# A change to a kernel

A Trainium2 kernel in Tile for eight cores. Each change is traced through the code before it is run; then its result is given, and at the end why.

## The inputs

From the reference program:

~~~python
D_MODEL = 1024
BATCH = 1
SEQ = 1024
DEPTH = 2
HEAD_DIM = 64
Q_HEADS = 8
KV_HEADS = 2
GROUP = Q_HEADS // KV_HEADS
ATTN_WIDTH = Q_HEADS * HEAD_DIM
KV_WIDTH = KV_HEADS * HEAD_DIM
WINDOW = 128
BLOCK = 128
POOL_WIDTH = D_MODEL - ATTN_WIDTH
POOL_WINDOWS = (2, 4, 8, 16)
POOL_GROUPS = len(POOL_WINDOWS)
POOL_GC = POOL_WIDTH // POOL_GROUPS
EVEN_IN = ATTN_WIDTH + 2 * KV_WIDTH + ATTN_WIDTH + POOL_WIDTH + POOL_WIDTH
EVEN_MIX = ATTN_WIDTH + POOL_WIDTH
CONV_WIDTH = D_MODEL
CONV_K = 31
ODD_IN = 3 * CONV_WIDTH
EPS = 1e-6
NEG = -1e30
N_EVEN = (DEPTH + 1) // 2
N_ODD = DEPTH // 2
DEPTH_2 = 1
N_META = 16
D_MIX = D_MODEL
D_ATTN = D_MIX // 2
N_ATTN_HEADS = D_ATTN // HEAD_DIM
D_CONV = D_MIX - D_ATTN
N_CONV_GROUPS = D_CONV // HEAD_DIM
CONV_WIDTH_2 = 3
D_FF = 4 * D_MODEL
Q_BLOCK = 128
EPS_2 = 1e-5
NEG_INF = -1e30
D_IN_PROJ = 3 * D_ATTN + N_ATTN_HEADS + 3 * D_CONV
_drawn_inputs = setup_float32
def setup_float32(seed=0):
    out = dict(first_inputs(seed))
    for name, value in second_inputs(seed + 1).items():
        if name != "x":
            out[name + "_2"] = value
    return out
def setup_float32(seed=0):
    import zlib
    import numpy as np
    out = dict(_drawn_inputs(seed))
    spreads = {}
    factors = {'a_sinks': 3.003,
     'c_ln_b': 3.596,
     'norm_mix_g_2': 3.249,
     'out_norm_g_2': 40.784,
     'norm_mlp_g_2': 12.432,
     'final_norm_g_2': 19.163}
    for name, (base, spread) in spreads.items():
        noise = np.random.default_rng([zlib.crc32(name.encode()), seed]).standard_normal(out[name].shape)
        drawn = base * np.exp(spread * noise) if base else spread * noise
        out[name] = __import__('jax').numpy.asarray(drawn.astype(out[name].dtype))
    for name, factor in factors.items():
        out[name] = (out[name] * factor).astype(out[name].dtype)
    return out
def setup_inputs():
    return {k: jnp.asarray(v).astype(jnp.bfloat16) for k, v in setup_float32(0).items()}
~~~

## The kernel

This version passes the check below.

~~~python
from contextlib import ExitStack
import numpy as np
import ml_dtypes
from concourse import mybir
import concourse.bass as bass
BF = mybir.dt.bfloat16
F32 = mybir.dt.float32
AF = mybir.ActivationFunctionType
OP = mybir.AluOpType
AX = mybir.AxisListType
PE = mybir.EngineType.PE
SP = mybir.EngineType.SP
G8 = [list(range(8))]
NEG = -1e30
def input_shard_spec():
    return {}
def _consts():
    bf = ml_dtypes.bfloat16
    ident = np.eye(128, dtype=np.float32)
    q = np.arange(128)[:, None]
    j = np.arange(256)[None, :]
    dist = q + 128 - j
    base = np.where((dist >= 0) & (dist < 128), -dist, NEG).astype(np.float32)
    base0 = np.where(j < 128, NEG, base)
    tri = np.where(np.arange(128)[None, :] <= q, 0.0, NEG)
    blk = (np.arange(128)[:, None] // 64 == np.arange(128)[None, :] // 64) / 64.0
    i4 = (np.arange(128)[:, None] % 32 == np.arange(32)[None, :])
    le = (np.arange(128)[:, None] <= np.arange(128)[None, :])
    last = np.repeat((np.arange(128) == 127)[:, None], 128, axis=1)
    m9 = np.zeros((128, 1040))
    for b in range(9):
        m9[b, b * 128:(b + 1) * 128] = 1.0
    fixed = np.concatenate([ident, tri, blk, i4, le, last, m9], axis=1).astype(bf)
    percore = np.stack([base0] + [base] * 7).astype(bf)
    row = np.zeros((8, 4 * 128 + 2), dtype=np.float32)
    for c in range(8):
        t = c * 128 + np.arange(128)
        for g, w in enumerate((2, 4, 8, 16)):
            row[c, g * 128:(g + 1) * 128] = 1.0 / np.minimum(t + 1, w)
        row[c, 512] = 1.0 if c > 0 else 0.0
        row[c, 513] = 0.0 if c > 0 else 1.0
    return fixed, percore, row
def kernel(tc, ins, outs):
    nc = tc.nc
    pid = nc.partition_id()
    fixed_np, percore_np, row_np = _consts()
    fixed_d = nc.inline_tensor(fixed_np, name="fixed_tab")
    percore_d = nc.inline_tensor(percore_np, name="percore_tab")
    row_d = nc.inline_tensor(row_np, name="row_tab")
    with tc.sbuf_pool(name="wts", bufs=9) as wp, \
         tc.sbuf_pool(name="cst", bufs=1) as cp, \
         tc.sbuf_pool(name="keep", bufs=1) as keep_, ExitStack() as phase, \
         tc.psum_pool(name="ps", bufs=2) as pp, \
         tc.manual_schedule(engines={PE, SP}):
        cur = {}
        def after(d, p):
            tc.add_manual_dep(d.ins, p.ins.name, mybir.DependencyInfo(mybir.DependencyClass.NoSync, mybir.DependencyReason.DATA))
        pool_pow = []
        def chain(d, p):
            tc.add_manual_dep(d.ins, p.ins.name, mybir.DependencyInfo(mybir.DependencyClass.Sync, mybir.DependencyReason.DATA))
        def new_phase(name):
            phase.close()
            cur["p"] = phase.enter_context(tc.sbuf_pool(name=name, bufs=1, reuse_waits="tile"))
        new_phase("early")
        def act(shape, dt, name, bufs=1, tag=None):
            return cur["p"].tile(shape, dt, name=name, tag=tag or name, bufs=bufs)
        def keep(shape, dt, name, bufs=1, tag=None):
            return keep_.tile(shape, dt, name=name, tag=tag or name, bufs=bufs)
        def big(dt=F32, shape=None):
            return pp.tile(shape or [128, 1024], dt, name="big", tag="big", bufs=2)
        def mm(dt=F32, shape=None):
            return pp.tile(shape or [128, 512], dt, name="mm", tag="mm", bufs=2)
        def tp(shape=None, dt=BF):
            return pp.tile(shape or [128, 8, 128], dt, name="tp", tag="tp", bufs=2)
        last_w = []
        def wload(src, width=512, kt=8):
            t = wp.tile([128, kt, width], BF, name="w", tag="w")
            d = nc.sync.dma_start(out=t[:], in_=src)
            if len(last_w) >= 3:
                chain(d, last_w[-3])
            if hold:
                chain(d, hold.pop())
            last_w.append(d)
            return t
        hold = []
        def colchunk(name, c0, n=512):
            src = ins[name][0].rearrange("(k p) n -> p k n", p=128)
            return wload(src[:, :, c0:c0 + n], n)
        x_prev = cp.tile([128, 1024], BF, name="x_prev")
        x_own = cp.tile([128, 1024], BF, name="x_own")
        xin = ins["x"][0]
        nc.sync.dma_start(out=x_own[:], in_=xin[bass.ds(pid * 128, 128), :])
        pp_ = (pid + 7) % 8
        nc.sync.dma_start(out=x_prev[:], in_=xin[bass.ds(pp_ * 128, 128), :])
        fixed = cp.tile([128, 1712], BF, name="fixed")
        nc.scalar.dma_start(out=fixed[:, 0:416], in_=fixed_d[:, 0:416])
        ident = fixed[:, 0:128]
        tri = fixed[:, 128:256]
        blk1 = fixed[:, 256:384]
        i4 = fixed[:, 384:416]
        le_b = fixed[:, 416:544]
        last_b = fixed[:, 544:672]
        m9 = fixed[0:9, 672:1712]
        gb4 = cp.tile([128, 4, 1024], BF, name="gb4")
        def gload(i, src):
            nc.sync.dma_start(out=gb4[:, i], in_=src.partition_broadcast(128).rearrange("p o n -> p (o n)"))
        gload(0, ins["pre_norm"][0:1, :])
        w_kv = colchunk("a_w_in", 512, 256)
        dwv = cp.tile([124, 2, 128], BF, name="dwv")
        nc.scalar.dma_start(out=dwv[:], in_=ins["c_dw_w"][0].rearrange("t o (k p) -> (t o k) p", p=128).rearrange("(b r) p -> r b p", b=2))
        base = cp.tile([128, 256], BF, name="base")
        nc.scalar.dma_start(out=base[:], in_=percore_d[bass.ds(pid, 1)].rearrange("o p n -> (o p) n"))
        sinks = cp.tile([128, 8], BF, name="sinks")
        nc.scalar.dma_start(out=sinks[:], in_=ins["a_sinks"][0:1, :].partition_broadcast(128).rearrange("p o n -> p (o n)"))
        w_q = colchunk("a_w_in", 0)
        rowt = cp.tile([128, 514], F32, name="rowt")
        nc.sync.dma_start(out=rowt[:], in_=row_d[bass.ds(pid, 1), :].partition_broadcast(128).rearrange("p o n -> p (o n)"))
        flag = rowt[:, 512:513]
        nflag = rowt[:, 513:514]
        w_ga = colchunk("a_w_in", 768)
        w_u = colchunk("a_w_in", 1280)
        poolw = cp.tile([128, 4, 128], BF, name="poolw")
        nc.sync.dma_start(out=poolw[:], in_=ins["b_pool_w"][0].rearrange("g c d -> c g d"))
        vec = cp.tile([64, 128], BF, name="vec")
        r = 0
        off = {}
        def vrow(name, apx, n):
            nonlocal r
            off[name] = r
            nc.sync.dma_start(out=vec[r:r + n, :], in_=apx)
            r += n
        vrow("psc", ins["b_pool_scale"][0].rearrange("(k p) -> k p", p=128), 4)
        vrow("dwb", ins["c_dw_b"][0].rearrange("(k p) -> k p", p=128), 8)
        vrow("lng", ins["c_ln_g"][0].rearrange("(k p) -> k p", p=128), 8)
        vrow("lnb", ins["c_ln_b"][0].rearrange("(k p) -> k p", p=128), 8)
        vrow("ong", ins["out_norm_g_2"][0].rearrange("(k p) -> k p", p=128), 8)
        vrow("cw2", ins["conv_w_2"][0].rearrange("t (k p) -> (t k) p", p=128), 12)
        nvec = r
        w_gb = colchunk("a_w_in", 1792)
        gpost = cp.tile([128, 2, 1024], BF, name="gpost")
        nc.sync.dma_start(out=gpost[:], in_=ins["post_norm"][:, :].partition_broadcast(128))
        w_o = [colchunk("ab_w_out", 0), colchunk("ab_w_out", 512)]
        gload(1, ins["pre_norm"][1:2, :])
        w2src = ins["w_in_2"][0].rearrange("(k p) n -> p k n", p=128)
        meta = cp.tile([16, 1024], BF, name="meta")
        bf8 = cp.tile([128, 8], BF, name="bf8")
        bfm = cp.tile([16, 1], BF, name="bfm")
        nc.sync.dma_start(out=fixed[:, 416:1712], in_=fixed_d[:, 416:1712])
        wf = cp.tile([128, 8, 8], BF, name="wf")
        wkm = cp.tile([128, 8, 64], BF, name="wkm")
        wvm = cp.tile([128, 8, 64], BF, name="wvm")
        wfm = cp.tile([128, 8, 1], BF, name="wfm")
        gfin = cp.tile([128, 1024], BF, name="gfin")
        def late_loads():
            nc.sync.dma_start(out=bf8[:], in_=ins["b_f_2"][0:1, :].partition_broadcast(128).rearrange("p o n -> p (o n)"))
            nc.sync.dma_start(out=bfm[:], in_=ins["b_f_2"][0:1, bass.ds(pid, 1)].partition_broadcast(16).rearrange("p o n -> p (o n)"))
            nc.sync.dma_start(out=meta[:], in_=ins["meta_tokens_2"][:, :])
            gload(2, ins["norm_mix_g_2"][:, :])
            nc.sync.dma_start(out=wf[:], in_=w2src[:, :, 1536:1544])
            nc.sync.dma_start(out=wkm[:], in_=w2src[:, :, bass.ds(pid * 64 + 512, 64)])
            nc.sync.dma_start(out=wvm[:], in_=w2src[:, :, bass.ds(pid * 64 + 1024, 64)])
            nc.sync.dma_start(out=wfm[:], in_=w2src[:, :, bass.ds(pid + 1536, 1)])
            gload(3, ins["norm_mlp_g_2"][:, :])
            nc.sync.dma_start(out=gfin[:], in_=ins["final_norm_g_2"].rearrange("(o n) -> o n", o=1).partition_broadcast(128).rearrange("p o n -> p (o n)"))
        def pv(name, n):
            return vt[:, off[name]:off[name] + n]
        slid = cp.tile([128, 8, 128], BF, name="slid")
        for h in range(8):
            nc.vector.tensor_scalar(slid[:, h, :], ident, float(2.0 ** -(h + 1)), None, op0=OP.mult)
        ones = cp.tile([128, 128], BF, name="ones")
        nc.vector.memset(ones[:], 1.0)
        nsink = cp.tile([128, 8], F32, name="nsink")
        nc.vector.tensor_scalar(nsink[:], sinks[:], -1.0, None, op0=OP.mult)
        def bc(apx, n):
            return apx.unsqueeze(2).to_broadcast([apx.shape[0], apx.shape[1], n])
        mhalf = cp.tile([128, 1], F32, name="mhalf")
        nc.vector.memset(mhalf[:], -0.5)
        epst = cp.tile([128, 2], F32, name="epst")
        nc.vector.memset(epst[:, 0:1], 1e-5)
        nc.vector.memset(epst[:, 1:2], 64e-5)
        log_set = [False]
        def rsqrt(out, v, eps):
            n, w = v.shape
            if log_set[0]:
                e = epst[0:n, 0:1] if eps == 1e-5 else epst[0:n, 1:2]
                nc.scalar.activation(out, v, AF.Ln, bias=e)
                nc.scalar.activation(out, out, AF.Exp, scale=-0.5)
            else:
                assert w == 1
                nc.gpsimd.tensor_scalar(out, v, eps, None, op0=OP.add)
                nc.gpsimd.tensor_tensor(out, out, mhalf[0:n, :], op=OP.pow)
        def msq(halves, n, eps, nm):
            sq = keep([128, 1024], BF, "sqj")
            ss = keep([n, 2], F32, "ss_" + nm)
            for i, hx in enumerate(halves):
                nc.scalar.activation(sq[0:n, 512 * i:512 * i + 512], hx, AF.Square, scale=1.0 / 32, accum_out=ss[:, i:i + 1])
            rs = keep([n, 1], F32, "rs_" + nm)
            nc.vector.scalar_tensor_tensor(rs[:], ss[:, 0:1], eps, ss[:, 1:2], op0=OP.add, op1=OP.add)
            if log_set[0]:
                nc.scalar.activation(rs[:], rs[:], AF.Ln)
                nc.scalar.activation(rs[:], rs[:], AF.Exp, scale=-0.5)
            else:
                pool_pow.append(nc.gpsimd.tensor_tensor(rs[:], rs[:], mhalf[0:n, :], op=OP.pow))
            return rs
        def norm_T(halves, n, eps, g, dst, nm, lo=None):
            xg = keep([128, 2, 512], F32, "xg")
            for i, hx in enumerate(halves):
                nc.vector.tensor_tensor(xg[0:n, i], hx, g[0:n, 512 * i:512 * i + 512], op=OP.mult)
            rs = msq(halves, n, eps, nm)
            xn = keep([128, 2, 512], BF, "xn")
            nc.vector.tensor_scalar(xn[0:n, 0], xg[0:n, 0], rs[:], None, op0=OP.mult)
            nc.scalar.mul(xn[0:n, 1], xg[0:n, 1], rs[:])
            srcs = [(xn, dst)]
            if lo is not None:
                xl = keep([128, 2, 512], BF, "xl")
                for i in range(2):
                    nc.vector.scalar_tensor_tensor(xl[0:n, i], xg[0:n, i], rs[:], xn[0:n, i], op0=OP.mult, op1=OP.subtract)
                srcs.append((xl, lo))
            for sx, d in srcs:
                for i in range(2):
                    t = tp([128, 4, n])
                    for k in range(4):
                        nc.tensor.transpose(t[:, k, :], sx[0:n, i, k * 128:(k + 1) * 128], ident[0:n, 0:n])
                    if i == 0:
                        nc.vector.tensor_copy(d[:, 0:4], t[:])
                    else:
                        nc.scalar.copy(d[:, 4:8], t[:])
        def halves_of(t):
            return [t[:, 0:512], t[:, 512:1024]]
        def proj_T(out, w, c0, rhs, n, m=128):
            for k in range(8):
                nc.tensor.matmul(out, w[:, k, c0:c0 + m], rhs(k), start=(k == 0), stop=(k == 7))
        dp = tp([128, 2, 124])
        for b in range(2):
            nc.tensor.transpose(dp[:, b, :], dwv[:, b, :], ident[0:124, 0:124])
        dwt = cp.tile([128, 8, 32], BF, name="dwt")
        nc.vector.memset(dwt[:], 0.0)
        nc.vector.tensor_scalar(dwt[:, :, 0:31], dp[:].rearrange("p b r -> p (b r)").rearrange("p (t k) -> p k t", k=8), 0.5, None, op0=OP.mult)
        diag_ops = []
        diagT = act([128, 8, 32, 32], BF, "diagT")
        for c in range(8):
            d = nc.gpsimd.tensor_tensor(diagT[:, c], i4.unsqueeze(1).to_broadcast([128, 32, 32]), dwt[:, c].unsqueeze(2).to_broadcast([128, 32, 32]), op=OP.mult)
            diag_ops.append(d)
        identf = cp.tile([128, 128], F32, name="identf")
        nc.gpsimd.tensor_copy(identf[:], ident)
        onesf = cp.tile([128, 128], F32, name="onesf")
        nc.gpsimd.memset(onesf[:], 1.0)
        xnT = act([128, 8, 256], BF, "xnT")
        norm_T(halves_of(x_own), 128, 1e-6, gb4[:, 0], xnT[:, :, 128:256], "o")
        norm_T(halves_of(x_prev), 128, 1e-6, gb4[:, 0], xnT[:, :, 0:128], "p")
        for d in diag_ops:
            after(d, pool_pow[-1])
        def xo(k):
            return xnT[:, k, 128:256]
        ps = mm(shape=[128, 256])
        proj_T(ps[:], w_kv, 0, lambda k: xnT[:, k, :], 256)
        kT = act([128, 2, 256], BF, "kT")
        for kv in range(2):
            nc.scalar.copy(kT[0:64, kv, :], ps[64 * kv:64 * kv + 64, :])
            nc.vector.tensor_copy(kT[64:128, kv, :], ps[64 * kv:64 * kv + 64, :])
        ps = mm(shape=[128, 2, 128])
        for b in range(2):
            for k in range(8):
                nc.tensor.matmul(ps[:, b, :], xnT[:, k, b * 128:(b + 1) * 128], w_kv[:, k, 128:256],
                                 start=(k == 0), stop=(k == 7))
        v0 = act([128, 2, 128], BF, "v0")
        nc.vector.tensor_copy(v0[:], ps[:])
        ps = mm(shape=[128, 4, 128])
        for g in range(4):
            proj_T(ps[:, g, :], w_q, g * 128, xo, 128)
        qT = act([128, 4, 128], BF, "qT")
        nc.scalar.mul(qT[:], ps[:], 0.125)
        P = act([128, 8, 256], F32, "P")
        Pb16 = act([128, 8, 256], BF, "Pb16")
        nmx = act([128, 8], F32, "nmx")
        rmax = act([128, 8], F32, "rmax")
        ssum = act([128, 8], F32, "ssum")
        sc = []
        for half in range(2):
            s4 = big(shape=[128, 2, 2, 256])
            sc.append(s4)
            for pr in range(2):
                for e in range(2):
                    h = half * 4 + pr * 2 + e
                    sl = slice(64 * (h % 2), 64 * (h % 2) + 64)
                    o = s4[:, e, pr, :]
                    nc.tensor.matmul(o, qT[sl, h // 2, :], kT[sl, h // 4, :], start=True, stop=False)
                    nc.tensor.matmul(o, slid[:, h, :], base[:], start=False, stop=True)
            hs = slice(half * 4, half * 4 + 4)
            nc.vector.tensor_reduce(rmax[:, hs].rearrange("p (c b) -> p b c", b=2), s4[:], AX.X, OP.max)
            nc.vector.scalar_tensor_tensor(nmx[:, hs], rmax[:, hs], -1.0, nsink[:, hs], op0=OP.mult, op1=OP.min)
            for e in range(4):
                h = half * 4 + e
                nc.scalar.activation(P[:, h, :], s4[:, e % 2, e // 2, :], AF.Exp, bias=nmx[:, h:h + 1], accum_out=ssum[:, h:h + 1])
        ps = mm(shape=[128, 4, 128])
        for g in range(4):
            proj_T(ps[:, g, :], w_ga, g * 128, xo, 128)
        gsil = act([128, 4, 4, 128], F32, "gsil")
        tga = gsil[:, 0]
        nc.scalar.activation(tga, ps[:], AF.Tanh, scale=0.5)
        sga = gsil[:, 1]
        nc.vector.scalar_tensor_tensor(sga, tga, 1.0, ps[:], op0=OP.add, op1=OP.mult)
        uT = act([128, 4, 144], F32, "uT")
        for gp in range(2):
            ps = mm(shape=[128, 2, 144])
            for g in range(2):
                for k in range(8):
                    nc.tensor.matmul(ps[:, g, :], w_u[:, k, (gp * 2 + g) * 128:(gp * 2 + g + 1) * 128],
                                     xnT[:, k, 112:256], start=(k == 0), stop=(k == 7))
            nc.scalar.copy(uT[:, gp * 2:gp * 2 + 2, 16:144], ps[:, :, 16:144])
            nc.vector.tensor_scalar(uT[:, gp * 2:gp * 2 + 2, 0:16], ps[:, :, 0:16], flag, None, op0=OP.mult)
        ps = mm(shape=[128, 4, 128])
        for g in range(4):
            proj_T(ps[:, g, :], w_gb, g * 128, xo, 128)
        tgb = gsil[:, 2]
        nc.scalar.activation(tgb, ps[:], AF.Tanh, scale=0.5)
        sgb = gsil[:, 3]
        nc.vector.scalar_tensor_tensor(sgb, tgb, 1.0, ps[:], op0=OP.add, op1=OP.mult)
        esk = act([128, 8], F32, "esk")
        nc.vector.tensor_tensor(esk[:], nmx[:], nsink[:], op=OP.subtract)
        nc.scalar.activation(esk[:], esk[:], AF.Exp)
        den = act([128, 8], F32, "den")
        nc.vector.tensor_tensor(den[:], ssum[:], esk[:], op=OP.add)
        nc.vector.reciprocal(den[:], den[:])
        PT = act([128, 8, 2, 128], BF, "PT")
        for h in range(8):
            nc.vector.tensor_scalar(Pb16[:, h, :], P[:, h, :], den[:, h:h + 1], 0.5, op0=OP.mult, op1=OP.mult)
        yT = act([128, 8, 128], BF, "yT")
        for half in range(2):
            t = tp([128, 4, 2, 128])
            for e in range(4):
                for b in range(2):
                    nc.tensor.transpose(t[:, e, b, :], Pb16[:, half * 4 + e, b * 128:(b + 1) * 128], ident)
            if half == 0:
                nc.vector.tensor_copy(PT[:, 0:4], t[:])
            else:
                nc.scalar.copy(PT[:, 4:8], t[:])
        ps = mm(shape=[128, 4, 128])
        for h in range(8):
            for b in range(2):
                nc.tensor.matmul(ps[64 * (h % 2):64 * (h % 2) + 64, h // 2, :], v0[:, b, 64 * (h // 4):64 * (h // 4) + 64],
                                 PT[:, h, b, :], start=(b == 0), stop=(b == 1))
        nc.vector.tensor_tensor(yT[:, 0:4, :], ps[:], sga, op=OP.mult)
        vp = tp([128, nvec])
        nc.tensor.transpose(vp[:], vec[0:nvec, :], ident[0:nvec, 0:nvec])
        vt = cp.tile([128, nvec], F32, name="vt")
        nc.vector.tensor_copy(vt[:], vp[:])
        psc_h = cp.tile([128, 4], F32, name="psc_h")
        nc.vector.tensor_scalar(psc_h[:], pv("psc", 4), 0.5, None, op0=OP.mult)
        lnt = cp.tile([128, 2, 8], F32, name="lnt")
        nc.vector.tensor_scalar(lnt[:, 0], pv("lng", 8), 0.5, None, op0=OP.mult)
        nc.vector.tensor_scalar(lnt[:, 1], pv("lnb", 8), 0.5, None, op0=OP.mult)
        s2 = act([128, 4, 144], F32, "s2")
        s4_ = act([128, 4, 144], F32, "s4_")
        s8 = act([128, 4, 144], F32, "s8")
        pm = act([128, 4, 128], F32, "pm")
        pb = act([128, 4, 128], BF, "pb")
        gp = nc.gpsimd
        gp.tensor_tensor(s2[:, :, 1:144], uT[:, :, 1:144], uT[:, :, 0:143], op=OP.add)
        gp.tensor_tensor(s4_[:, 1:4, 3:144], s2[:, 1:4, 3:144], s2[:, 1:4, 1:142], op=OP.add)
        gp.tensor_tensor(s8[:, 2:4, 7:144], s4_[:, 2:4, 7:144], s4_[:, 2:4, 3:140], op=OP.add)
        rw = rowt[:, 0:512].rearrange("p (g t) -> p g t", g=4)
        gp.tensor_tensor(pm[:, 3, :], s8[:, 3, 16:144], s8[:, 3, 8:136], op=OP.add)
        gp.tensor_tensor(pm[:, 3, :], pm[:, 3, :], rw[:, 3, :], op=OP.mult)
        gp.tensor_tensor(pm[:, 0, :], s2[:, 0, 16:144], rw[:, 0, :], op=OP.mult)
        gp.tensor_tensor(pm[:, 1, :], s4_[:, 1, 16:144], rw[:, 1, :], op=OP.mult)
        gp.tensor_tensor(pm[:, 2, :], s8[:, 2, 16:144], rw[:, 2, :], op=OP.mult)
        nc.vector.tensor_tensor(pb[:], pm[:], uT[:, :, 16:144], op=OP.subtract)
        ps = mm(shape=[128, 4, 128])
        for g in range(4):
            nc.tensor.matmul(ps[:, g, :], poolw[:, g, :], pb[:, g, :], start=True, stop=True)
        for g in range(4):
            nc.vector.scalar_tensor_tensor(yT[:, 4 + g, :], ps[:, g, :], psc_h[:, g:g + 1], sgb[:, g, :], op0=OP.mult, op1=OP.mult)
        def out_proj(lhs, ws, order=tuple(range(8))):
            o = [mm(), mm()]
            for n in range(2):
                for i, k in enumerate(order):
                    nc.tensor.matmul(o[n][:], lhs[:, k, :], ws[n][:, k, :], start=(i == 0), stop=(i == 7))
            return o
        def post_res(o, xres, layer, nm):
            tmp = keep([128, 2, 512], F32, "xg")
            for i in range(2):
                nc.vector.tensor_tensor(tmp[:, i], o[i][:], gpost[:, layer, 512 * i:512 * i + 512], op=OP.mult)
            rs = msq([o[0][:], o[1][:]], 128, 1e-6, nm)
            xn_ = keep([128, 1024], F32, "xr_" + nm)
            for i in range(2):
                sl = slice(512 * i, 512 * i + 512)
                nc.vector.scalar_tensor_tensor(xn_[:, sl], tmp[:, i], rs[:], xres[:, sl], op0=OP.mult, op1=OP.add)
            return xn_
        o = out_proj(yT, w_o)
        w_c = {}
        for n in ("a0", "b0", "a1", "b1", "g0", "g1"):
            w_c[n] = colchunk("c_w_in", {"a": 0, "b": 1024, "g": 2048}[n[0]] + 512 * int(n[1]))
        late_loads()
        w_co = [colchunk("c_w_out", 0), colchunk("c_w_out", 512)]
        x1 = post_res(o, x_own[:], 0, "l0")
        hT = act([128, 8, 128], BF, "hT")
        norm_T(halves_of(x1), 128, 1e-6, gb4[:, 1], hT[:], "h1")
        def ho(k):
            return hT[:, k, :]
        Gl = act([128, 8, 164], BF, "Gl")
        nc.gpsimd.memset(Gl[:, :, 160:164], 0.0)
        hsrc = act([128, 8, 32], BF, "hsrc")
        for j in range(2):
            ab = big(shape=[128, 2, 4, 128])
            for q in range(4):
                proj_T(ab[:, 0, q, :], w_c["a%d" % j], q * 128, ho, 128)
            for q in range(4):
                proj_T(ab[:, 1, q, :], w_c["b%d" % j], q * 128, ho, 128)
            tb = act([128, 4, 128], F32, "tb", tag=("s2", "s8")[j])
            nc.scalar.activation(tb[:], ab[:, 1], AF.Tanh, scale=0.5)
            nc.vector.scalar_tensor_tensor(Gl[:, 4 * j:4 * j + 4, 32:160], tb[:], 1.0, ab[:, 0], op0=OP.add, op1=OP.mult)
        nc.vector.tensor_copy(hsrc[:], Gl[:, :, 128:160])
        hall = act([128, 8, 8, 32], BF, "hall", tag="xnT")
        def exchange(dst, src, acq, **pat):
            with tc.collective(replica_groups=G8, shared_outs=[acq], sems=1) as cc:
                (recv,) = cc.sems
                inc = cc.remote_dma_broadcast_einops(dst, src, remote_sem=recv, **pat)
                cc.wait_inc(recv, inc, acquire=[acq])
        exchange(hall[:], hsrc[:], hall[:], repeat="R p a f -> S p R a f")
        vpid = nc.vector.partition_id()
        prevs = (vpid + 7) % 8
        hc = nc.vector.tensor_scalar(Gl[:, :, 0:32], hall[:, bass.ds(prevs, 1)].rearrange("p o a f -> p (o a) f"), flag, None, op0=OP.mult)
        tg = act([128, 8, 128], F32, "tg", tag="P")
        sg = act([128, 8, 128], F32, "sg")
        cf = act([128, 8, 128], F32, "cf")
        cfb = act([128, 8, 128], BF, "cfb", tag="PT")
        sqc = act([128, 8, 128], BF, "sqc", tag="Pb16")
        def gate(j):
            gps = mm(shape=[128, 4, 128])
            for q in range(4):
                proj_T(gps[:, q, :], w_c["g%d" % j], q * 128, ho, 128)
            sl = slice(4 * j, 4 * j + 4)
            nc.scalar.activation(tg[:, sl], gps[:], AF.Tanh, scale=0.5)
            nc.vector.scalar_tensor_tensor(sg[:, sl], tg[:, sl], 1.0, gps[:], op0=OP.add, op1=OP.mult)
        def conv1(cs):
            z = act([128, 4, 3, 131], BF, "z%d" % cs[0], tag="gsil" if cs[0] == 3 else "xnT")
            zp = [big(shape=[128, 2, 512]) for _ in range(2)]
            for ci, c in enumerate(cs):
                for kk in range(8):
                    for g in range(4):
                        sl = slice(32 * g, 32 * g + 32)
                        nc.tensor.matmul(zp[g // 2][:, g % 2, ci * 131:ci * 131 + 131],
                                         diagT[sl, c, 4 * kk:4 * kk + 4, :].rearrange("p j m -> p (j m)"),
                                         Gl[sl, c, 2 + 4 * kk:133 + 4 * kk], start=(kk == 0), stop=(kk == 7))
            n = len(cs) * 131
            for h in range(2):
                src = zp[h][:, :, 0:n]
                dst = z[:, 2 * h:2 * h + 2].rearrange("p g c s -> p g (c s)")[:, :, 0:n]
                if h == 0:
                    nc.vector.tensor_copy(dst, src)
                else:
                    nc.scalar.copy(dst, src)
            return z
        cps = {}
        def conv2(cs, z):
            for ci, c in enumerate(cs):
                if c % 4 == 0:
                    cps[c // 4] = tp([128, 4, 128], F32)
                o_ = cps[c // 4]
                for j in range(4):
                    for g in range(4):
                        nc.tensor.matmul(o_[32 * g:32 * g + 32, c % 4, :], ident[:, 32 * j:32 * j + 32],
                                         z[:, g, ci, j:j + 128], start=(j == 0), stop=(j == 3))
                nc.scalar.activation(cf[:, c, :], o_[:, c % 4, :], AF.Identity, bias=pv("dwb", 8)[:, c:c + 1])
                if c % 4 == 3:
                    sl = slice(c - 3, c + 1)
                    nc.vector.tensor_copy(cfb[:, sl], cf[:, sl])
                    nc.vector.tensor_tensor(sqc[:, sl], cf[:, sl], cf[:, sl], op=OP.mult)
        gate(0)
        z0 = conv1((0, 1, 2))
        gate(1)
        z1 = conv1((3, 4, 5))
        conv2((0, 1, 2), z0)
        z2 = conv1((6, 7))
        conv2((3, 4, 5), z1)
        conv2((6, 7), z2)
        st = big(shape=[128, 2, 512])
        for c in range(8):
            nc.tensor.matmul(st[:, 0, 0:1], cfb[:, c, :], ones[:, 0:1], start=(c == 0), stop=(c == 7))
        for c in range(8):
            nc.tensor.matmul(st[:, 1, 0:1], sqc[:, c, :], ones[:, 0:1], start=(c == 0), stop=(c == 7))
        mu = act([128, 1], F32, "mu")
        nc.vector.tensor_scalar(mu[:], st[:, 0, 0:1], 1.0 / 1024, None, op0=OP.mult)
        mu2 = act([128, 1], F32, "mu2")
        nc.vector.tensor_tensor(mu2[:], mu[:], mu[:], op=OP.mult)
        var = act([128, 1], F32, "var")
        nc.vector.scalar_tensor_tensor(var[:], st[:, 1, 0:1], 1.0 / 1024, mu2[:], op0=OP.mult, op1=OP.subtract)
        nc.vector.tensor_scalar(var[:], var[:], 0.0, None, op0=OP.max)
        rl = act([128, 1], F32, "rl")
        rsqrt(rl[:], var[:], 1e-6)
        dg = act([128, 2, 128], F32, "dg")
        nc.vector.tensor_scalar(dg[:, 0], identf[:], rl[:], None, op0=OP.mult)
        nc.vector.tensor_scalar(dg[:, 1], identf[:], rl[:], mu[:], op0=OP.mult, op1=OP.mult)
        bps_ = mm(shape=[128, 2, 128])
        nc.tensor.matmul(bps_[:].rearrange("p a t -> p (a t)"), onesf[:], dg[:].rearrange("p a t -> p (a t)"), start=True, stop=True)
        def bcm(apx):
            return apx.unsqueeze(1).to_broadcast([128, 8, 128])
        ee = act([128, 8, 128], F32, "ee", tag="P")
        wt = act([128, 2, 8, 128], F32, "wt", tag="gsil")
        wz = wt[:, 0]
        tn = wt[:, 1]
        y1T = act([128, 8, 128], BF, "y1T")
        for h in range(2):
            hs = slice(4 * h, 4 * h + 4)
            nc.vector.tensor_tensor(ee[:, hs], cf[:, hs], bps_[:, 0].unsqueeze(1).to_broadcast([128, 4, 128]), op=OP.mult)
            nc.vector.tensor_tensor(ee[:, hs], ee[:, hs], bps_[:, 1].unsqueeze(1).to_broadcast([128, 4, 128]), op=OP.subtract)
        for h in range(2):
            hs = slice(4 * h, 4 * h + 4)
            for c in range(4 * h, 4 * h + 4):
                if c % 4 < 2:
                    nc.scalar.activation(wz[:, c, :], ee[:, c, :], AF.Identity, bias=lnt[:, 1, c:c + 1], scale=lnt[:, 0, c:c + 1])
                else:
                    nc.vector.tensor_scalar(wz[:, c, :], ee[:, c, :], lnt[:, 0, c:c + 1], lnt[:, 1, c:c + 1], op0=OP.mult, op1=OP.add)
            tanh_last = nc.scalar.activation(tn[:, hs], wz[:, hs], AF.Tanh)
            nc.gpsimd.tensor_tensor(wz[:, hs], wz[:, hs], sg[:, hs], op=OP.mult)
            nc.vector.scalar_tensor_tensor(y1T[:, hs], tn[:, hs], 1.0, wz[:, hs], op0=OP.add, op1=OP.mult)
        o = out_proj(y1T, w_co)
        w_2 = {}
        for n, c0 in (("k", 512), ("q", 0), ("v", 1024), ("cg", 2056), ("u", 2568), ("bg", 1544)):
            if n == "k":
                hold.append(hc)
            w_2[n] = colchunk("w_in_2", c0)
        w_o2 = [colchunk("w_out_2", 0), colchunk("w_out_2", 512)]
        pre_set = nc.scalar.preload_act_table_set("natural_log_exp_and_others")
        tc.add_manual_dep(pre_set.ins, tanh_last.ins.name, mybir.DependencyInfo(mybir.DependencyClass.NoSync, mybir.DependencyReason.DATA))
        new_phase("late")
        h2 = act([128, 8, 144], BF, "h2")
        norm_T(halves_of(meta), 16, 1e-5, gb4[:, 2], h2[:, :, 0:16], "m")
        kA = act([128, 1040], BF, "kA")
        qA = act([128, 1024], BF, "qA")
        kB = act([65, 1040], BF, "kB")
        qB = act([65, 1024], BF, "qB")
        kX = act([128, 1040], BF, "kX")
        qX = act([128, 1024], BF, "qX")
        nc.vector.memset(kA[64:128, :], 0.0)
        nc.vector.memset(qA[64:128, :], 0.0)
        nc.vector.memset(qA[64:73, :], 1.0)
        nc.vector.memset(qA[96:105, :], 1.0)
        nc.vector.memset(kB[64:65, :], 1.0)
        mk = mm(shape=[128, 512])
        for k in range(8):
            nc.tensor.matmul(mk[0:64, 0:16], wkm[:, k, :], h2[:, k, 0:16], start=(k == 0), stop=(k == 7))
        for k in range(8):
            nc.tensor.matmul(mk[0:16, 64:128], h2[:, k, 0:16], wvm[:, k, :], start=(k == 0), stop=(k == 7))
        for k in range(8):
            nc.tensor.matmul(mk[0:16, 128:129], h2[:, k, 0:16], wfm[:, k, :], start=(k == 0), stop=(k == 7))
        nc.vector.tensor_copy(kX[0:64, 1024:1040], mk[0:64, 0:16])
        nc.vector.tensor_tensor(kX[64:128, 1024:1040], mk[0:64, 0:16], kX[0:64, 1024:1040], op=OP.subtract)
        nc.vector.tensor_copy(kA[0:64, 1024:1040], mk[0:64, 0:16])
        nc.vector.tensor_copy(kB[0:64, 1024:1040], mk[0:64, 0:16])
        vm = act([16, 66], BF, "vm")
        nc.vector.memset(vm[:, 64:66], 1.0)
        nc.vector.tensor_copy(vm[:, 0:64], mk[0:16, 64:128])
        fz = act([128, 9], F32, "fz")
        nc.vector.memset(fz[:], 0.0)
        nc.vector.tensor_tensor(fz[0:16, 8:9], mk[0:16, 128:129], bfm[:], op=OP.add)
        lef = cp.tile([128, 128], F32, name="lef")
        nc.gpsimd.tensor_copy(lef[:], le_b)
        lastf = cp.tile([128, 128], F32, name="lastf")
        nc.gpsimd.tensor_copy(lastf[:], last_b)
        x2 = post_res(o, x1[:], 1, "l1")
        log_set[0] = True
        h2l = act([128, 8, 128], BF, "h2l")
        norm_T(halves_of(x2), 128, 1e-5, gb4[:, 2], h2[:, :, 16:144], "h2", lo=h2l)
        def h2o(k):
            return h2[:, k, 16:144]
        ks = act([128, 8, 128], BF, "ks")
        qs = act([128, 8, 128], BF, "qs")
        kh = act([128, 4, 128], BF, "kh")
        vs = act([128, 8, 66], BF, "vs")
        nc.gpsimd.memset(vs[:, :, 64:66], 1.0)
        kl = act([128, 4, 128], F32, "kl")
        for n, dst, sc_, hi, lo in (("k", ks, 1.0, 0, 64), ("q", qs, 0.125, 64, 0)):
            ps = mm(shape=[128, 4, 128])
            for q in range(4):
                for k in range(8):
                    nc.tensor.matmul(ps[:, q, :], w_2[n][:, k, q * 128:(q + 1) * 128], h2o(k), start=(k == 0), stop=False)
                for k in range(8):
                    nc.tensor.matmul(ps[:, q, :], w_2[n][:, k, q * 128:(q + 1) * 128], h2l[:, k, :], start=False, stop=(k == 7))
            nc.scalar.mul(kh[:], ps[:], sc_)
            nc.vector.scalar_tensor_tensor(kl[:], ps[:], sc_, kh[:], op0=OP.mult, op1=OP.subtract)
            for par in range(2):
                e1, e2 = (nc.vector.tensor_copy, nc.scalar.copy) if par == 0 else (nc.gpsimd.tensor_copy, nc.vector.tensor_copy)
                e1(dst[hi:hi + 64, par::2, :], kh[64 * par:64 * par + 64])
                e2(dst[lo:lo + 64, par::2, :], kl[64 * par:64 * par + 64])
        fp = tp([128, 8], F32)
        for k in range(8):
            nc.tensor.matmul(fp[:], h2o(k), wf[:, k, :], start=(k == 0), stop=(k == 7))
        ps = mm()
        for k in range(8):
            nc.tensor.matmul(ps[:], h2o(k), w_2["v"][:, k, :], start=(k == 0), stop=(k == 7))
        nc.vector.tensor_tensor(fz[:, 0:8], fp[:], bf8[:], op=OP.add)
        la = act([128, 9], F32, "la")
        nc.scalar.activation(la[:], fz[:], AF.Abs)
        nc.scalar.activation(la[:], la[:], AF.Exp, scale=-1.0)
        nc.scalar.activation(la[:], la[:], AF.Ln, bias=1.0)
        lf = act([128, 9], F32, "lf")
        nc.vector.scalar_tensor_tensor(lf[:], fz[:], 0.0, la[:], op0=OP.min, op1=OP.subtract)
        nc.scalar.copy(vs[:, :, 0:64], ps[:].rearrange("p (h d) -> p h d", h=8))
        clp = tp([128, 9], F32)
        nc.tensor.matmul(clp[:, 0:8], lef[:], lf[:, 0:8], start=True, stop=True)
        nc.tensor.matmul(clp[0:16, 8:9], lef[0:16, 0:16], lf[0:16, 8:9], start=True, stop=True)
        cs = act([128, 8, 1], F32, "cs")
        nc.vector.tensor_copy(cs[:], clp[:, 0:8].unsqueeze(2))
        cm = act([128, 1], F32, "cm")
        nc.vector.memset(cm[:], 0.0)
        nc.vector.tensor_copy(cm[0:16, :], clp[0:16, 8:9])
        kr = kX[:, 0:1024].rearrange("p (r t) -> p r t", r=8)
        qr = qX[:].rearrange("p (r t) -> p r t", r=8)
        vr = act([128, 8, 66], BF, "vr")
        cr = act([128, 8, 1], F32, "cr")
        with tc.collective(replica_groups=G8, shared_outs=[kr, qr, vr[:], cr[:]], sems=1) as cc:
            (recv,) = cc.sems
            tot = cc.remote_dma_broadcast_einops(kr, ks[:], remote_sem=recv, rearrange="R d S t -> S d R t")
            tot += cc.remote_dma_broadcast_einops(qr, qs[:], remote_sem=recv, rearrange="R d S t -> S d R t")
            tot += cc.remote_dma_broadcast_einops(vr[:], vs[:], remote_sem=recv, rearrange="R p S d -> S p R d")
            tot += cc.remote_dma_broadcast_einops(cr[:], cs[:], remote_sem=recv, rearrange="R p S a -> S p R a")
            cc.wait_inc(recv, tot, acquire=[kr, qr, vr[:], cr[:]])
        Cc = act([128, 4, 130], F32, "Cc")
        cgs = act([128, 4, 130], F32, "cgs")
        for hf in range(2):
            cu = big(shape=[128, 2, 512])
            for i, n in enumerate(("cg", "u")):
                for q in range(2):
                    proj_T(cu[:, i, q * 130:q * 130 + 130], w_2[n], (hf * 2 + q) * 128, lambda k: h2[:, k, 14:144], 130)
            nc.scalar.copy(cgs[:, 2 * hf:2 * hf + 2, :], cu[:, 0, 0:260].rearrange("p (a t) -> p a t", a=2))
            nc.vector.tensor_tensor(Cc[:, 2 * hf:2 * hf + 2, :], cgs[:, 2 * hf:2 * hf + 2, :],
                                    cu[:, 1, 0:260].rearrange("p (a t) -> p a t", a=2), op=OP.mult)
        csrc = act([128, 4, 2], F32, "csrc")
        nc.vector.tensor_copy(csrc[:], Cc[:, :, 128:130])
        call = act([128, 8, 4, 2], F32, "call")
        exchange(call[:], csrc[:], call[:], repeat="R p a f -> S p R a f")
        hl = act([128, 4, 2], F32, "hl")
        nc.vector.tensor_scalar(hl[:], Cc[:, :, 0:2], nflag, None, op0=OP.mult)
        cc_done = nc.vector.scalar_tensor_tensor(Cc[:, :, 0:2], call[:, bass.ds(prevs, 1)].rearrange("p o a f -> p (o a) f"), flag, hl[:], op0=OP.mult, op1=OP.add)
        hold.append(cc_done)
        w_f1 = [colchunk("w_ff1_2", 512 * i) for i in range(8)]
        f2 = ins["w_ff2_2"][0].rearrange("(k p) n -> p k n", p=128)
        w_f2 = [[wload(f2[:, 8 * i:8 * i + 8, 512 * n:512 * n + 512]) for i in range(4)] for n in range(2)]
        bps = mm(shape=[128, 4, 128])
        for q in range(4):
            proj_T(bps[:, q, :], w_2["bg"], q * 128, h2o, 128)
        bgs = act([128, 4, 128], F32, "bgs", tag="kl")
        nc.scalar.copy(bgs[:], bps[:])
        a2a_done = nc.vector.tensor_copy(kA[0:64, 0:1024], kX[0:64, 0:1024])
        nc.scalar.copy(qA[0:64, :], qX[64:128, :])
        tot_p = tp([128, 9], F32)
        nc.tensor.matmul(tot_p[:, 1:9], lastf[:], cr[:].rearrange("p r a -> p (r a)"), start=True, stop=True)
        ones9 = act([128, 9], F32, "ones9")
        nc.vector.memset(ones9[:], 1.0)
        nc.tensor.matmul(tot_p[:, 0:1], onesf[0:16, :], lf[0:16, 8:9], start=True, stop=True)
        tot_s = act([128, 9], F32, "tot_s")
        nc.vector.tensor_copy(tot_s[:], tot_p[:])
        offs = act([128, 9], F32, "offs")
        nc.vector.tensor_tensor_scan(offs[:], ones9[:], tot_s[:], 0.0, op0=OP.mult, op1=OP.add)
        negc = act([128, 9], F32, "negc")
        nc.vector.scalar_tensor_tensor(negc[:, 0:8], cr[:].rearrange("p r a -> p (r a)"), -1.0, offs[:, 0:8], op0=OP.mult, op1=OP.subtract)
        nc.vector.tensor_scalar(negc[:, 8:9], cm[:], -1.0, None, op0=OP.mult)
        ctp = tp([9, 128], F32)
        nc.tensor.matmul(ctp[:], negc[:], identf[:], start=True, stop=True)
        chi = act([9, 128], BF, "chi")
        nc.vector.tensor_copy(chi[:], ctp[:])
        clo = act([9, 128], BF, "clo")
        nc.vector.tensor_tensor(clo[:], ctp[:], chi[:], op=OP.subtract)
        for r0, cx in ((64, chi), (96, clo)):
            nc.vector.tensor_tensor(kA[r0:r0 + 9, 0:1024].rearrange("p (b t) -> p b t", b=8), m9[:, 0:1024].rearrange("p (b t) -> p b t", b=8),
                                    cx[:].unsqueeze(1).to_broadcast([9, 8, 128]), op=OP.mult)
            nc.vector.tensor_tensor(kA[r0:r0 + 9, 1024:1040], m9[:, 1024:1040], cx[:, 0:16], op=OP.mult)
        nc.gpsimd.tensor_copy(kB[0:64, 0:1024], kX[0:64, 0:1024])
        nc.scalar.copy(qB[0:64, :], qX[64:128, :])
        nm2 = act([128, 8, 2], F32, "nm2")
        nmb = act([128, 8], BF, "nmb")
        v1 = vr
        def rowmax(i):
            n = (i + 1) * 128
            q_ = qA[0:105, i * 128:(i + 1) * 128]
            qx = qX[:, i * 128:(i + 1) * 128]
            s = big()
            sm_ = mm(shape=[128, 16]) if i == 7 else None
            for c0 in range(0, n, 512):
                c1 = min(n, c0 + 512)
                last = c1 == n
                nc.tensor.matmul(s[:, c0:c1], q_, kA[0:105, c0:c1], start=True, stop=False)
                nc.tensor.matmul(s[:, c0:c1], qx, kX[:, c0:c1], start=False, stop=not last)
                if last:
                    nc.tensor.matmul(s[:, n - 128:n], ident, tri, start=False, stop=True)
            mt = sm_[:] if i == 7 else s[:, n:n + 16]
            nc.tensor.matmul(mt, q_, kA[0:105, 1024:1040], start=True, stop=False)
            nc.tensor.matmul(mt, qx, kX[:, 1024:1040], start=False, stop=True)
            if i < 7:
                nc.vector.tensor_reduce(nmb[:, i:i + 1], s[:, 0:n + 16], AX.X, OP.max, negate=True)
            else:
                nc.vector.tensor_reduce(nm2[:, i, 0:1], s[:, 0:n], AX.X, OP.max, negate=True)
                nc.vector.tensor_reduce(nm2[:, i, 1:2], mt, AX.X, OP.max, negate=True)
                nc.vector.tensor_tensor(nmb[:, i:i + 1], nm2[:, i, 0:1], nm2[:, i, 1:2], op=OP.min)
        def maxrow(hf):
            t = tp([1, 512], F32)
            for e in range(4):
                i = 4 * hf + e
                nc.tensor.matmul(t[:, e * 128:(e + 1) * 128], nmb[:, i:i + 1], ident, start=True, stop=True)
            nc.scalar.copy(qB[64:65, 512 * hf:512 * hf + 512], t[:])
        pts = {}
        pts_all = act([128, 9, 512], BF, "pts")
        def probs(hf):
            for b in list(range(4 * hf + 4)) + [8]:
                q0 = 512 * hf if b == 8 else max(512 * hf, 128 * b)
                q1 = 512 * hf + 512
                m = 16 if b == 8 else 128
                kc = slice(128 * b, 128 * b + m)
                s = (mm if b % 2 else big)(shape=[128, 512])
                o_ = s[0:m, 0:q1 - q0]
                diag = b < 8 and b >= 4 * hf
                nc.tensor.matmul(o_, kB[:, kc], qB[:, q0:q1], start=True, stop=False)
                nc.tensor.matmul(o_, kX[:, kc], qX[:, q0:q1], start=False, stop=not diag)
                if diag:
                    nc.tensor.matmul(s[:, 0:128], tri, ident, start=False, stop=True)
                pt = pts_all[:, b]
                nc.scalar.activation(pt[0:m, q0 - 512 * hf:512], o_, AF.Exp, bias=negc[0:m, b:b + 1])
                pts[hf, b] = pt
        pvt = {}
        def pv_(hf):
            pvt[hf] = tp([128, 4, 66], F32)
            for e in range(4):
                i = 4 * hf + e
                oo = pvt[hf][:, e, :]
                qs_ = slice(128 * e, 128 * e + 128)
                for b in range(i + 1):
                    nc.tensor.matmul(oo, pts[hf, b][:, qs_], v1[:, b, :], start=(b == 0), stop=False)
                nc.tensor.matmul(oo, pts[hf, 8][0:16, qs_], vm[:], start=False, stop=True)
        yn = act([128, 8, 64], BF, "yn")
        def finish(hf):
            sl = slice(4 * hf, 4 * hf + 4)
            y_ = pvt[hf][:, :, 0:64]
            sq_ = act([128, 4, 64], F32, "sq2", bufs=2)
            nc.scalar.activation(sq_[:], y_, AF.Square)
            dn = act([128, 4], F32, "dn", bufs=2)
            nc.vector.tensor_copy(dn[:], pvt[hf][:, :, 64])
            nc.vector.scalar_tensor_tensor(dn[:], dn[:], 64e-5, dn[:], op0=OP.mult, op1=OP.mult)
            s_ = act([128, 4], F32, "s2h", bufs=2)
            nc.vector.tensor_reduce(s_[:], sq_[:], AX.X, OP.add)
            nc.vector.tensor_tensor(s_[:], s_[:], dn[:], op=OP.add)
            nc.scalar.activation(s_[:], s_[:], AF.Ln)
            nc.scalar.activation(s_[:], s_[:], AF.Exp, scale=-0.5)
            nc.vector.tensor_tensor(yn[:, sl, :], y_, bc(s_[:], 64), op=OP.mult)
        for i in range(6):
            rowmax(i)
        maxrow(0)
        rowmax(6)
        rowmax(7)
        probs(0)
        maxrow(1)
        pv_(0)
        finish(0)
        probs(1)
        pv_(1)
        finish(1)
        yr = act([128, 8, 64], BF, "yr")
        exchange(yr[:], yn[:], yr[:], rearrange="R p S d -> S p R d")
        cv = act([128, 4, 128], F32, "cv")
        cwv = pv("cw2", 12)
        for q in range(4):
            nc.vector.tensor_scalar(cv[:, q, :], Cc[:, q, 0:128], cwv[:, q:q + 1], None, op0=OP.mult)
            nc.vector.scalar_tensor_tensor(cv[:, q, :], Cc[:, q, 1:129], cwv[:, 4 + q:5 + q], cv[:, q, :], op0=OP.mult, op1=OP.add)
            nc.vector.scalar_tensor_tensor(cv[:, q, :], Cc[:, q, 2:130], cwv[:, 8 + q:9 + q], cv[:, q, :], op0=OP.mult, op1=OP.add)
        yc = act([128, 4, 128], F32, "yc")
        nc.vector.tensor_tensor(yc[:], cv[:], bgs[:], op=OP.mult)
        ysq = act([128, 4, 128], BF, "ysq")
        nc.vector.tensor_tensor(ysq[:], yc[:], yc[:], op=OP.mult)
        y2T = act([128, 8, 128], BF, "y2T")
        sps = mm()
        nc.tensor.matmul(sps[:], blk1, ysq[:].rearrange("p a t -> p (a t)"), start=True, stop=True)
        rc = act([128, 512], F32, "rc")
        rsqrt(rc[:], sps[:], 1e-5)
        og = pv("ong", 8)
        og8 = act([128, 4], F32, "og8")
        nc.vector.tensor_scalar(og8[:], og[:, 0:4], 8.0, None, op0=OP.mult)
        for q in range(4):
            nc.vector.scalar_tensor_tensor(y2T[:, 4 + q, :], yc[:, q, :], og[:, 4 + q:5 + q], rc[:, q * 128:(q + 1) * 128], op0=OP.mult, op1=OP.mult)
        t = tp([128, 4, 128])
        yrf = yr[:].rearrange("p h d -> p (h d)")
        for q in range(4):
            nc.tensor.transpose(t[:, q, :], yrf[:, q * 128:(q + 1) * 128], ident)
        nc.vector.tensor_tensor(y2T[:, 0:4, :], t[:], bc(og8[:], 128), op=OP.mult)
        o = out_proj(y2T, w_o2, (4, 5, 6, 7, 0, 1, 2, 3))
        x3 = act([128, 1024], F32, "x3")
        for i in range(2):
            sl = slice(512 * i, 512 * i + 512)
            nc.vector.tensor_tensor(x3[:, sl], o[i][:], x2[:, sl], op=OP.add)
        h3 = act([128, 8, 128], BF, "h3")
        norm_T(halves_of(x3), 128, 1e-5, gb4[:, 3], h3[:], "h3")
        aT = act([128, 32, 128], BF, "aT", tag="yall")
        for i in range(8):
            ps = mm(shape=[128, 4, 128])
            for q in range(4):
                proj_T(ps[:, q, :], w_f1[i], q * 128, lambda k: h3[:, k, :], 128)
            rl_ = act([128, 4, 128], F32, "rl_", bufs=2)
            nc.scalar.activation(rl_[:], ps[:], AF.Relu)
            nc.vector.tensor_tensor(aT[:, 4 * i:4 * i + 4, :], rl_[:], rl_[:], op=OP.mult)
        x4g = act([128, 2, 1024], F32, "x4g", tag="pts")
        x4 = x4g[:, 0]
        xg4 = x4g[:, 1].rearrange("p (n f) -> p n f", n=2)
        for n in range(2):
            o = mm()
            for k in range(32):
                nc.tensor.matmul(o[:], aT[:, k, :], w_f2[n][k // 8][:, k % 8, :], start=(k == 0), stop=(k == 31))
            sl = slice(512 * n, 512 * n + 512)
            nc.vector.tensor_tensor(x4[:, sl], o[:], x3[:, sl], op=OP.add)
            nc.vector.tensor_tensor(xg4[:, n], x4[:, sl], gfin[:, sl], op=OP.mult)
        rs = msq(halves_of(x4), 128, 1e-5, "fin")
        yo = act([128, 1024], BF, "yo")
        nc.vector.tensor_scalar(yo[:, 0:512], xg4[:, 0], rs[:], None, op0=OP.mult)
        nc.scalar.mul(yo[:, 512:1024], xg4[:, 1], rs[:])
        yall = act([128, 8, 1024], BF, "yall")
        exchange(yall[:], yo[:], yall[:], repeat="R p f -> S p R f")
        nc.sync.dma_start(out=outs[0][0].rearrange("(r p) f -> p r f", p=128), in_=yall[:])
~~~

## The check

Each version is built for the chip and then run in the instruction-level simulator with its race detector on. The run must end, and the outputs must be finite and agree with the reference within bounds. A version can fail by a data race, a semaphore race, a deadlock, NaN or inf, wrong values, a read of memory that it has not written, or a refusal by the build. The simulator fills memory that was never written with NaN and refuses most reads of bytes that still belong to an earlier tile. Tile gives a tile its slot at its first write; tiles of one tag take their slots in the order in which the code first writes them, while other ready work may be reordered; a deadlock over slots is found when the kernel is built.

## Change 1, to the kernel above

~~~diff
--- before.py
+++ after.py
@@ -3,6 +3,7 @@
 import ml_dtypes
 from concourse import mybir
 import concourse.bass as bass
+from concourse.libnrt import PhysicalAddress, get_dma_mask_from_physical, logical_to_physical_core_id
 BF = mybir.dt.bfloat16
 F32 = mybir.dt.float32
 AF = mybir.ActivationFunctionType
@@ -525,6 +526,7 @@
         pre_set = nc.scalar.preload_act_table_set("natural_log_exp_and_others")
         tc.add_manual_dep(pre_set.ins, tanh_last.ins.name, mybir.DependencyInfo(mybir.DependencyClass.NoSync, mybir.DependencyReason.DATA))
         new_phase("late")
+        log_set[0] = True
         h2 = act([128, 8, 144], BF, "h2")
         norm_T(halves_of(meta), 16, 1e-5, gb4[:, 2], h2[:, :, 0:16], "m")
         kA = act([128, 1040], BF, "kA")
@@ -533,11 +535,11 @@
         qB = act([65, 1024], BF, "qB")
         kX = act([128, 1040], BF, "kX")
         qX = act([128, 1024], BF, "qX")
-        nc.vector.memset(kA[64:128, :], 0.0)
-        nc.vector.memset(qA[64:128, :], 0.0)
-        nc.vector.memset(qA[64:73, :], 1.0)
-        nc.vector.memset(qA[96:105, :], 1.0)
-        nc.vector.memset(kB[64:65, :], 1.0)
+        nc.gpsimd.memset(kA[64:128, :], 0.0)
+        nc.gpsimd.memset(qA[64:128, :], 0.0)
+        nc.gpsimd.memset(qA[64:73, :], 1.0)
+        nc.gpsimd.memset(qA[96:105, :], 1.0)
+        nc.gpsimd.memset(kB[64:65, :], 1.0)
         mk = mm(shape=[128, 512])
         for k in range(8):
             nc.tensor.matmul(mk[0:64, 0:16], wkm[:, k, :], h2[:, k, 0:16], start=(k == 0), stop=(k == 7))
@@ -560,7 +562,6 @@
         lastf = cp.tile([128, 128], F32, name="lastf")
         nc.gpsimd.tensor_copy(lastf[:], last_b)
         x2 = post_res(o, x1[:], 1, "l1")
-        log_set[0] = True
         h2l = act([128, 8, 128], BF, "h2l")
         norm_T(halves_of(x2), 128, 1e-5, gb4[:, 2], h2[:, :, 16:144], "h2", lo=h2l)
         def h2o(k):
@@ -633,7 +634,9 @@
         exchange(call[:], csrc[:], call[:], repeat="R p a f -> S p R a f")
         hl = act([128, 4, 2], F32, "hl")
         nc.vector.tensor_scalar(hl[:], Cc[:, :, 0:2], nflag, None, op0=OP.mult)
-        cc_done = nc.vector.scalar_tensor_tensor(Cc[:, :, 0:2], call[:, bass.ds(prevs, 1)].rearrange("p o a f -> p (o a) f"), flag, hl[:], op0=OP.mult, op1=OP.add)
+        call2 = act([128, 8, 4, 2], F32, "call2")
+        cc_done = nc.gpsimd.tensor_copy(call2[:], call[:])
+        nc.vector.scalar_tensor_tensor(Cc[:, :, 0:2], call[:, bass.ds(prevs, 1)].rearrange("p o a f -> p (o a) f"), flag, hl[:], op0=OP.mult, op1=OP.add)
         hold.append(cc_done)
         w_f1 = [colchunk("w_ff1_2", 512 * i) for i in range(8)]
         f2 = ins["w_ff2_2"][0].rearrange("(k p) n -> p k n", p=128)
@@ -812,5 +815,15 @@
         nc.vector.tensor_scalar(yo[:, 0:512], xg4[:, 0], rs[:], None, op0=OP.mult)
         nc.scalar.mul(yo[:, 512:1024], xg4[:, 1], rs[:])
         yall = act([128, 8, 1024], BF, "yall")
-        exchange(yall[:], yo[:], yall[:], repeat="R p f -> S p R f")
+        with tc.collective(replica_groups=G8, shared_outs=[yall[:]], sems=1) as cc:
+            (recv,) = cc.sems
+            for arm in tc.SwitchCoreId([mybir.EngineType.Pool], n=256):
+                rank = arm.logical % 8
+                root = arm.logical - rank
+                phys = [logical_to_physical_core_id(root + r_, arm.node_id_4, trn_type="TRN2") for r_ in range(8)]
+                to = PhysicalAddress.from_phys(phys[0])
+                masks = [get_dma_mask_from_physical(p_, phys[0]) for p_ in phys]
+                cc.remote_dma(yall[:, rank], yo[:], remote_sem=recv, pid=to.pnc, routing_id=to.rid, dma_engine_mask=masks[rank])
+                if rank == 0:
+                    cc.wait_inc(recv, sum(m_.bit_count() for m_ in masks), acquire=[yall[:]])
         nc.sync.dma_start(out=outs[0][0].rearrange("(r p) f -> p r f", p=128), in_=yall[:])
~~~

### Trace

1. Hunks, in order.
- Import of `PhysicalAddress`, `get_dma_mask_from_physical`, `logical_to_physical_core_id`: names only.
- `log_set[0] = True` moves up from after `x2 = post_res(...)` to just after `new_phase("late")`. It touches `rs_m`, `rs_l1` and the ScalarE table set.
- Five memsets on `kA`, `qA`, `kB` move from VectorE to GpSimd.
- `call2`, [128, 8, 4, 2] F32, is new, 256 B per partition. `cc_done` becomes a GpSimd copy `call` to `call2`. The `Cc` update stays on VectorE, and `hold` now carries the copy.
- The final `exchange` of `yall` becomes a collective with 256 core arms. Each arm sends `yo` to `yall[:, rank]` on one destination, and the `recv` wait appears only where `rank == 0`.

2. The move of `log_set`. Two calls of `msq` change path: "m" with 16 rows and "l1" with 128. The statistic is `(ss0 + eps) + ss1`, so it already contains eps and is positive before `AF.Ln`. Then `AF.Exp, scale=-0.5` gives the inverse square root, as the pow did. Does any later line still use the pow list? `after(d, pool_pow[-1])` runs much earlier in the text, when norms "o" and "p" have filled the list. Nothing there becomes empty.

3. Are the tables right for "m" and "l1"? `preload_act_table_set("natural_log_exp_and_others")` precedes both and is ordered after `tanh_last`. The Trainium skill's ScalarE page gives one set holding both exp and ln, and says that the compiler back end puts in a load before an activation that needs one. Running ahead of the preload could cost a table load, but it would not change a value. This hunk preserves the arithmetic.

4. The memsets. All operands are SBUF bf16, which GpSimd can write. The ranges start at 64, 64, 64, 96 and 64. `qA[64:73]` and `qA[96:105]` overwrite parts of `qA[64:128]`, all on GpSimd. Cores own 16 partitions each, so any given partition is handled by the same core in both memsets: 64 to 72 by core 4 and 96 to 104 by core 6. The overlap is also a write after write that Tile tracks. Later writers are VectorE on `kA[64:73]`, `kA[96:105]` and ScalarE on `qB[64:65]`; `kB[64:65]` stays at one. The accesses of `kA` by other engines are tracked through the tile, so the engine move needs no hand-written wait.

5. The `call2` copy. `call` is acquired by `exchange(call[:], ...)` before the copy reads it, and both operands are SBUF float32. The copy writes the whole of `call2`, which nobody reads. Could the new `hold` make a cycle? The first `w_f1` load takes `hold.pop()` and has a Sync edge from the copy. The copy depends on `call`, which depends on `csrc` and hence on `w_2["cg"]` and `w_2["u"]`; those loads stand earlier in the SP order. No edge runs from `w_f1` back to `call`. The VectorE `Cc` update still orders its own later readers through `Cc`. The growth is 256 B, too small for a space sum.

6. The final collective, receiver side. For rank 0, `root` equals the logical id, `phys` has eight entries and `to` names `phys[0]`. Core 0 sends to slice 0; core 3 sends to slice 3 of core 0; core 7 to slice 7. All eight slices of core 0's `yall` receive 1024 bf16 elements per partition. The expected count is the sum of eight mask populations, and each sender uses `masks[rank]` with the same ordering of source and destination. The increment made per engine is inside `remote_dma`, whose lines are not printed; if it is one per engine, the sum matches.

7. Can a sender overwrite `aT` on core 0 too early? `yall` shares tag `yall` with `aT`, whose 32 x 128 x 2 = 8192 B occupy the front of a slot of 8 x 1024 x 2 = 16384 B. `shared_outs=[yall[:]]` is still declared to the collective for all of `G8`, so the readiness handshake is retained in the source. No removed line withdraws it.

8. Who writes `yall` on cores 1 to 7? In the old code, `repeat="R p f -> S p R f"` broadcast every core's `yo` to every receiver. In the new loop, `pid=to.pnc, routing_id=to.rid` always names `phys[0]`. Core 1 runs its arm with rank 1, writes slice 1 of core 0, and nothing sends to core 1. The same holds for core 4 and core 7. The destination expression `yall[:, rank]` carries the local name, yet its bytes go to core 0.

9. Does anything stop those cores from reading? `cc.wait_inc` lies under `if rank == 0`, so cores 1 to 7 wait for no data. The closing `nc.sync.dma_start(out=outs[0][0]..., in_=yall[:])` stands outside the arms and runs on all eight cores. On seven of them it reads 16384 B per partition that no instruction wrote as `yall`. The first 8192 B last held `aT`; the upper 8192 B lie beyond `aT` and are not given a value under this tag.

10. Could the read be harmless? That would need the check to ignore the other cores and the simulator to let a DMA read those bytes. No printed line restricts the final store to core 0 or limits the check to its output. The check names a read of memory not written, and a read of bytes still belonging to an earlier tile, as failures. The finite-value tests would come after that read.

11. The table change, memsets and held copy close. The fault is the final store on cores 1 to 7: it is reached on every schedule, because no sender targets them. The forecast is a refused read of unwritten or stale `yall` bytes. NaN or wrong output on those cores would be the later symptom. The main uncertainty is whether only core 0's result is examined.

Verdict before the run: it reads memory that it has not written, or goes out of bounds (chance of passing: 42 in 100).

### Result

The version read memory that it had not written, or went out of bounds.

~~~text
concourse.bass_interp.WorkerFailure: Worker process crashed during simulation: 2 (exit code 1), 3 (exit code 1), 4 (exit code 1), 5 (exit code 1), 6 (exit code 1), 7 (exit code 1), 8 (exit code 1)
Worker 2 raised RuntimeError: Attempt to read data for sbuf tensor yall_2543 (id: 228) accessed memory that's potentially conflicting with
- sg_789 (line 67, id: 99)
- cf_790 (line 67, id: 100)
- mu_1293 (line 67, 
~~~

## Trying a fix

Steps 8 and 9 found it. Workers 2 to 8, likely cores 1 to 7, crash; worker 2's line names yall_2543 against sg_789, cf_790 and mu_1293, earlier-phase tiles. Only core 0 receives `yall`, so the store belongs beside its `cc.wait_inc`, on Pool, the engine that switches.

~~~diff
--- before.py
+++ after.py
@@ -827,3 +827,3 @@
                 if rank == 0:
                     cc.wait_inc(recv, sum(m_.bit_count() for m_ in masks), acquire=[yall[:]])
-        nc.sync.dma_start(out=outs[0][0].rearrange("(r p) f -> p r f", p=128), in_=yall[:])
+                    nc.gpsimd.dma_start(out=outs[0][0].rearrange("(r p) f -> p r f", p=128), in_=yall[:])
~~~

Ranks 1 to 7 no longer read `yall`. In the rank 0 arm the store depends on the acquired buffer and waits for that arm's full count, after its own send. The gather to one core stays, and no space is added. The main risk is that the check also compares the output of the other seven cores, which is now unwritten. A smaller one is a plain store inside a collective's arm being refused. Chance of passing: 57 in 100.

The patched version passed the check.

The run confirms that the refused read is gone and that a store inside the rank 0 arm builds; the patched version was not run on a chip. It also passed with the outputs of the other seven cores unwritten, so that risk did not materialise in this check. The patch cures the fault. It gives up those seven stores and puts core 0's on the Pool queue; an SP store after the join, limited to core 0, is another place.

## Why change 1 failed

The rule is the check's: most reads of bytes that still belong to an earlier tile are refused, this store's among them, and a declared count puts no bytes in a buffer. Before the change, `exchange(yall[:], yo[:], yall[:], repeat="R p f -> S p R f")` filled `yall` on every core, which made the unguarded store safe everywhere.

On a chip those seven cores would store leftover SBUF bytes to their outputs (not run). Rank 0's data would be whole, so harm depends on whether the other outputs count; the printed lines do not say how they are compared.

The trace in hindsight. The forecast was right. Step 8 decided it, with "nothing sends to core 1", and step 9 followed it to the unguarded store.

Step 9 is false in the reason it gives for "cores 1 to 7 wait for no data", the place of `cc.wait_inc` under `if rank == 0`: the `wait_inc` in this arm only declares a count, and a dependent after the join waits for the largest count over the arms, with the join padding the other arms up to it. So in the failing version the store waits for that count on all cores; on those seven the padding makes it up, and what they lack is the data.

Step 4 is false in "any given partition is handled by the same core in both memsets": the Q7 cores are counted from the start partition of the operand, so partitions 96 to 104 fall to core 2 in `qA[64:128]` and to core 0 in `qA[96:105]`, not to core 6. Partitions 64 to 72 do share one core in both memsets, but it is core 0, not core 4. For partitions 96 to 104, on trn2 those two writes need an order between them. That did not cause this failure, since the patched version keeps the same memsets and passes.

Steps 6 and 7 leaned on unprinted lines: the increment per engine and the readiness handshake. The result settles step 10's doubt whether the simulator lets the store read those bytes: it refuses. The patched version keeps the same sends and declared count.

To carry over. When a broadcast to all cores is replaced by sends to one core, check every later read of the destination on the cores that no longer receive; a declared wait count supplies no bytes there.
